# A change to a kernel

A Trainium2 kernel in Tile for eight cores. Each change is traced through the code before it is run; then its result is given, and at the end why.

## The inputs

From the reference program:

~~~python
D_MODEL = 1024
BATCH = 1
SEQ = 2048
DEPTH = 1
CHUNK = 64
POOL_WIDTH = D_MODEL // 2
POOL_WINDOWS = (2, 4, 8, 16)
N_POOL_GROUPS = len(POOL_WINDOWS)
POOL_GROUP = POOL_WIDTH // N_POOL_GROUPS
SB_WIDTH = D_MODEL - POOL_WIDTH
SB_HEAD_DIM = 64
SB_HEADS = SB_WIDTH // SB_HEAD_DIM
Q_BLOCK = 128
D_FF = 4 * D_MODEL
PLE_DIM = 256
IN_WIDTH = POOL_WIDTH + 3 * SB_WIDTH
EPS = 1e-6
kernel_name = "hybrid_pool_stickbreaking_block"
_drawn_inputs = setup_float32
def setup_float32(seed: int = 0) -> dict:
    key = jax.random.key(0)
    ks = jax.random.split(key, 20)
    f32 = jnp.float32
    def nrm(k, shape, fan_in):
        return jax.random.normal(k, shape, f32) * (fan_in ** -0.5)
    def gain(k, shape):
        return 1.0 + 0.05 * jax.random.normal(k, shape, f32)
    return {
        "x": jax.random.normal(ks[0], (BATCH, SEQ, D_MODEL), f32),
        "p": jax.random.normal(ks[1], (DEPTH, BATCH, SEQ, PLE_DIM), f32),
        "g_mix_pre": gain(ks[2], (DEPTH, D_MODEL)),
        "w_in": nrm(ks[3], (DEPTH, D_MODEL, IN_WIDTH), D_MODEL),
        "w_pool": nrm(ks[4], (DEPTH, N_POOL_GROUPS, POOL_GROUP, POOL_GROUP), POOL_GROUP),
        "pool_scale": gain(ks[5], (DEPTH, POOL_WIDTH)),
        "g_sb": gain(ks[6], (DEPTH, SB_WIDTH)),
        "w_out": nrm(ks[7], (DEPTH, D_MODEL, D_MODEL), D_MODEL),
        "g_mix_post": gain(ks[8], (DEPTH, D_MODEL)),
        "g_mlp_pre": gain(ks[9], (DEPTH, D_MODEL)),
        "w_up": nrm(ks[10], (DEPTH, D_MODEL, D_FF), D_MODEL),
        "w_down": nrm(ks[11], (DEPTH, D_FF, D_MODEL), D_FF),
        "g_mlp_post": gain(ks[12], (DEPTH, D_MODEL)),
        "w_ple_gate": nrm(ks[13], (DEPTH, D_MODEL, D_MODEL), D_MODEL),
        "w_ple_proj": nrm(ks[14], (DEPTH, PLE_DIM, D_MODEL), PLE_DIM),
        "g_ple": gain(ks[15], (DEPTH, D_MODEL)),
    }
def setup_float32(seed=0):
    import zlib
    import numpy as np
    out = dict(_drawn_inputs(seed))
    spreads = {}
    factors = {}
    for name, (base, spread) in spreads.items():
        noise = np.random.default_rng([zlib.crc32(name.encode()), seed]).standard_normal(out[name].shape)
        drawn = base * np.exp(spread * noise) if base else spread * noise
        out[name] = __import__('jax').numpy.asarray(drawn.astype(out[name].dtype))
    for name, factor in factors.items():
        out[name] = (out[name] * factor).astype(out[name].dtype)
    return out
def setup_inputs():
    return {k: jnp.asarray(v).astype(jnp.bfloat16) for k, v in setup_float32(0).items()}
~~~

## The kernel

This version passes the check below.

~~~python
import numpy as np
import ml_dtypes
import concourse.bass as bass
from concourse import mybir
BF = mybir.dt.bfloat16
F32 = mybir.dt.float32
AF = mybir.ActivationFunctionType
ALU = mybir.AluOpType
GROUPS = [list(range(8))]
EPS = 1e-6
WINDOWS = (2, 4, 8, 16)
def input_shard_spec():
    return {}
def _tables():
    stat = np.zeros((128, 256), np.float32)
    stat[:, :128] = np.eye(128)
    t = np.arange(128)
    stat[:, 128:] = np.where(t[None, :] < t[:, None], 0.0, -30000.0)
    i = np.arange(128)
    own = np.zeros((8, 128, 4, 128), np.float32)
    halo = np.zeros((8, 32, 2, 4, 128), np.float32)
    d = i[None, :] - i[:, None]
    hd = i[None, :] - (np.arange(16)[:, None] - 16)
    for r in range(8):
        for g, w in enumerate(WINDOWS):
            cnt = np.minimum(128 * r + i + 1, w)[None, :]
            own[r, :, g] = np.where((d >= 0) & (d < w), 1.0 / cnt, 0.0) - (d == 0)
            if r > 0:
                halo[r, :16, 0, g] = np.where(hd < w, 1.0 / w, 0.0)
            halo[r, 16:, 1, g] = np.where(hd < w, 1.0 / w, 0.0)
    bf = ml_dtypes.bfloat16
    return stat.astype(bf), own.reshape(8, 128, 512).astype(bf), halo.reshape(8, 32, 1024).astype(bf)
class Value:
    def __init__(self, *slots):
        self.slots, self.writers, self.users = slots, [], []
class Op:
    __slots__ = ("eng", "dur", "fn", "deps", "succ", "lat", "alloc", "vals", "rank", "level", "i", "start", "end", "inst")
class Plan:
    SYNC = 0.13
    WAIT = {"PE": 0.2, "ACT": 0.5, "DVE": 0.5, "POOL": 0.5, "DMA": 0.6}
    GREEDY = ("mm", "hn", "h2T", "tmp", "gs")
    def __init__(self, capacity, now, free):
        self.cap, self.now, self.free, self.ops, self.line = dict(capacity), now, dict(free), [], {}
        self.level = 0.0
    def op(self, eng, dur, fn, r=(), w=(), lat=0.0):
        o = Op()
        o.eng, o.dur, o.fn, o.lat, o.i, o.inst = eng, dur, fn, lat, len(self.ops), None
        o.level = self.level
        o.deps, o.alloc, o.vals, o.succ, o.rank = set(), [], [], [], None
        for v in r:
            o.deps.update(v.writers)
        for v in w:
            o.deps.update(v.writers)
            if v.slots and not v.writers:
                o.alloc.append(v)
                for s in v.slots:
                    self.line.setdefault(s, []).append(v)
        o.deps.discard(o)
        for v in set(r) | set(w):
            v.users.append(o)
            o.vals.append(v)
        for v in w:
            v.writers.append(o)
        self.ops.append(o)
        return o
    def schedule(self):
        for o in self.ops:
            for d in o.deps:
                d.succ.append(o)
        for o in reversed(self.ops):
            o.rank = o.dur + o.lat + max((u.rank + self.SYNC for u in o.succ), default=0.0)
        for o in self.ops:
            o.start = o.end = None
        used, held = {}, {}
        left = {}
        pending = {}
        for o in self.ops:
            pending.setdefault(o.eng, []).append(o)
            for v in o.vals:
                left[v] = left.get(v, 0) + 1
        prio = {o: o.rank + o.level for o in self.ops}
        for e in pending:
            pending[e].sort(key=lambda o: (-prio[o], o.i))
        free = {e: self.free.get(e, self.now) for e in pending}
        frees = []
        t, done, order = self.now, 0, []
        while done < len(self.ops):
            for f in [f for f in frees if f[0] <= t + 1e-9]:
                frees.remove(f)
                used[f[1]] -= 1
            progress = False
            for e in pending:
                if free[e] > t + 1e-9:
                    continue
                ahead = []
                for o in pending[e]:
                    if any(t0 - t < self.WAIT.get(e, 0.0) * o.dur and l >= o.level + 50 for t0, l in ahead):
                        continue
                    if any(d.end is None or d.end + d.lat + (self.SYNC if d.eng != e else 0.02) > t + 1e-9 for d in o.deps):
                        if all(d.end is not None for d in o.deps):
                            ahead.append((max(d.end + d.lat + (self.SYNC if d.eng != e else 0.02) for d in o.deps), o.level))
                        continue
                    if any(used.get(s, 0) >= self.cap.get(s, 1) or (s not in self.GREEDY and self.line[s][0] is not v) for v in o.alloc for s in v.slots):
                        continue
                    for v in o.alloc:
                        for s in v.slots:
                            used[s] = used.get(s, 0) + 1
                            self.line[s].remove(v)
                    o.start, o.end = t, t + o.dur
                    free[e] = o.end
                    pending[e].remove(o)
                    order.append(o)
                    done += 1
                    progress = True
                    for v in o.vals:
                        left[v] -= 1
                        held[v] = max(held.get(v, 0.0), o.end + o.lat)
                        if left[v] == 0:
                            for s in v.slots:
                                frees.append((held[v] + self.SYNC, s))
                    break
            if not progress:
                nxt = [f[0] for f in frees] + [x for x in free.values() if x > t + 1e-9]
                for e in pending:
                    for o in pending[e]:
                        if all(d.end is not None for d in o.deps):
                            r = max([d.end + d.lat + (self.SYNC if d.eng != e else 0.02) for d in o.deps] or [0.0])
                            if r > t + 1e-9:
                                nxt.append(r)
                nxt = [x for x in nxt if x > t + 1e-9]
                if not nxt:
                    for e in pending:
                        for o in pending[e][:6]:
                            print(e, o.i, o.fn.__qualname__.split(".")[-2:], o.fn.__code__.co_firstlineno, o.dur, [d.i for d in o.deps if d.end is None], [s for v in o.alloc for s in v.slots], [v.slots for v in o.alloc], [self.line[s][0] is v for v in o.alloc for s in v.slots])
                    print(used)
                assert nxt, "no step can run"
                t = min(nxt)
        return order
def kernel(tc, ins, outs):
    nc = tc.nc
    x, p, out = ins["x"], ins["p"], outs[0]
    stat_np, own_np, halo_np = _tables()
    stat_d = nc.inline_tensor(stat_np, name="stat_tab")
    own_d = nc.inline_tensor(own_np, name="own_tab")
    halo_d = nc.inline_tensor(halo_np, name="halo_tab")
    pid = nc.sync.partition_id()
    from contextlib import ExitStack
    with ExitStack() as st:
        cst = st.enter_context(tc.sbuf_pool(name="cst", bufs=1))
        wk = st.enter_context(tc.sbuf_pool(name="wk", bufs=1))
        big = st.enter_context(tc.sbuf_pool(name="big", bufs=1))
        ps = st.enter_context(tc.psum_pool(name="ps", bufs=1))
        SLOT = 8192
        def place(slot, shape, dt, name, byte=0, bufs=1):
            return big.tile(shape, dt, name=name, tag=name, bufs=bufs, offset=slot * SLOT + byte)
        def psum(shape, dt, tag):
            bufs = {"z": 2, "tr": 1, "o": 1, "acc0": 1, "acc1": 1, "mm": 2}[tag]
            return ps.tile(shape, dt, name=tag, tag=tag, bufs=bufs)
        SY = mybir.DependencyInfo(mybir.DependencyClass.Sync, mybir.DependencyReason.DATA)
        def behind(load, inst):
            tc.add_manual_dep(load.ins, inst.ins.name, SY, reason="keeps the DMA queues short for an exchange")
        mh = cst.tile([128, 8], F32, name="mh")
        zero = cst.tile([128, 1], F32, name="zero")
        nc.gpsimd.memset(zero[:], 0.0)
        nc.gpsimd.memset(mh[:], -0.5)
        warm = cst.tile([128, 1], F32, name="warm")
        nc.scalar.activation(warm[:], zero[:], AF.Sigmoid)
        xt = [cst.tile([128, 1024], BF, name=f"x{T}") for T in range(2)]
        xh = place(4, [32, 1024], BF, "xh", 6144)
        for T in range(2):
            nc.sync.dma_start(out=xt[T][:], in_=x[0, bass.ds(pid * 128 + 1024 * T, 128), :])
        stat = cst.tile([128, 256], BF, name="stat")
        nc.scalar.dma_start(out=stat[:], in_=stat_d[:, :])
        ident = stat[:, 0:128]
        dmask = stat[:, 128:256]
        grow = cst.tile([24, 128], BF, name="grow")
        nc.scalar.dma_start(out=grow[0:8, :], in_=ins["g_mix_pre"][0].rearrange("(k p) -> k p", p=128))
        nc.scalar.dma_start(out=grow[8:16, :], in_=ins["g_mlp_pre"][0].rearrange("(k p) -> k p", p=128))
        nc.scalar.dma_start(out=grow[16:20, :], in_=ins["g_sb"][0].rearrange("(k p) -> k p", p=128))
        nc.scalar.dma_start(out=grow[20:24, :], in_=ins["pool_scale"][0].rearrange("(k p) -> k p", p=128))
        w_in = ins["w_in"][0].rearrange("(k p) n -> p k n", p=128)
        w_up = ins["w_up"][0].rearrange("(k p) n -> p k n", p=128)
        w_dn = ins["w_down"][0].rearrange("(f j p) n -> f p j n", p=128, j=4)
        w_gt = ins["w_ple_gate"][0].rearrange("(k p) n -> p k n", p=128)
        win = []
        def load_win(lo, slot):
            w = place(slot, [128, 8, 512], BF, f"win{slot}")
            nc.sync.dma_start(out=w[:], in_=w_in[:, :, lo:lo + 512])
            win.append(w)
        load_win(512, 0)
        load_win(1024, 1)
        nc.sync.dma_start(out=xh[0:16, :], in_=x[0, bass.ds((pid * 128 + 2032) % 2048, 16), :])
        nc.sync.dma_start(out=xh[16:32, :], in_=x[0, bass.ds(pid * 128 + 1008, 16), :])
        load_win(1536, 2)
        load_win(0, 3)
        Mo = [place(7, [128, 512], BF, f"Mo{T}", 3072 + 1024 * T) for T in range(2)]
        Mh = place(7, [32, 2, 512], BF, "Mh", 5120)
        wpool = cst.tile([128, 4, 128], BF, name="wpool")
        pt = [None, None]
        gbc = {}
        for n in ("g_mix_post", "g_mlp_post"):
            gbc[n] = cst.tile([128, 1024], BF, name=n)
        wout = place(8, [128, 8, 1024], BF, "wout")
        w_ot = ins["w_out"][0].rearrange("(k p) n -> p k n", p=128)
        rqk = [cst.tile([128, 8, 2, 128], BF, name=f"rqk{T}") for T in range(2)]
        rv = [cst.tile([128, 8, 64], BF, name=f"rv{T}") for T in range(2)]
        ro = [cst.tile([128, 8, 64], BF, name=f"ro{T}") for T in range(2)]
        def rsq(ms, w=1, scale2=None):
            rs = wk.tile([128, 8], F32, name="rs", tag="rs", bufs=6)[0:ms.shape[0], 0:w]
            nc.gpsimd.tensor_scalar(out=rs, in0=ms, scalar1=EPS, scalar2=None, op0=ALU.add)
            nc.gpsimd.tensor_tensor(out=rs, in0=rs, in1=mh[0:ms.shape[0], 0:w], op=ALU.pow)
            return rs
        def square(src, n, scale, ms):
            junk = wk.tile([128, 1024], BF, name="junk", tag="junk", bufs=1)
            nc.scalar.activation(junk[0:src.shape[0], 0:n], src, AF.Square, scale=scale, accum_out=ms)
        def msq():
            return wk.tile([128, 2], F32, name="ms", tag="ms", bufs=6)
        hnT = place(4, [128, 8, 288], BF, "hnT")
        hh = place(7, [128, 8, 32], BF, "hh", 7168)
        mqk = [place(5, [64, 8, 2, 128], BF, f"mqk{T}", 4096 * T) for T in range(2)]
        mv = [place(6, [128, 8, 64], BF, f"mv{T}", 6144 + 1024 * T) for T in range(2)]
        gT = cst.tile([128, 24], F32, name="gT")
        def norm(src, P):
            ms = msq()
            square(src, 1024, 1.0 / 32, ms[0:P, 0:1])
            rs = rsq(ms[0:P, 0:1])
            hn = wk.tile([128, 1024], BF, name="hn", tag="hn", bufs=2)
            nc.vector.tensor_scalar(out=hn[0:P, :], in0=src, scalar1=rs, scalar2=None, op0=ALU.mult)
            return hn
        def norm_T(hn, P, dst, tag="tr"):
            tp = psum([128, 8, 128], BF, tag)
            for k in range(8):
                nc.tensor.transpose(tp[:, k, 0:P], hn[0:P, k * 128:(k + 1) * 128], ident[0:P, 0:P])
            for (lo, n, d) in dst:
                nc.vector.tensor_tensor(out=d, in0=tp[:, :, lo:lo + n], in1=gT[:, 0:8].unsqueeze(2).to_broadcast([128, 8, n]), op=ALU.mult)
            return tp
        colA = (16, 160)
        dd = {}
        def qk(T, c, half=None):
            c0 = colA[T]
            if half != 1:
                dd["qk", T, c] = psum([128, 4, 128], F32, "mm")
            q4 = dd["qk", T, c]
            for h in range(4) if half is None else (2 * half, 2 * half + 1):
                for k in range(8):
                    nc.tensor.matmul(q4[:, h, :], lhsT=win[c][:, k, h * 128:(h + 1) * 128], rhs=hnT[:, k, c0:c0 + 128], start=(k == 0), stop=(k == 7))
        def qk_evac(T, c):
            q4 = dd["qk", T, c]
            mv_ = mqk[T][:, :, c, :].rearrange("p (j g) t -> p g j t", g=2)
            nc.vector.tensor_copy(mv_[:, 0], q4[0:64])
            nc.scalar.copy(mv_[:, 1], q4[64:128])
        def vproj(T, half=None):
            c0 = colA[T]
            if half != 1:
                dd["v", T] = psum([128, 512], F32, "mm")
            v = dd["v", T]
            for k in range(8) if half is None else range(4 * half, 4 * half + 4):
                nc.tensor.matmul(v[:], lhsT=hnT[:, k, c0:c0 + 128], rhs=win[2][:, k, :], start=(k == 0), stop=(k == 7))
        def v_evac(T):
            v = dd["v", T]
            nc.vector.tensor_copy(mv[T][:], v[:].rearrange("p (h c) -> p h c", h=8))
        om = [cst.tile([128, 8, 64], BF, name=f"om{T}") for T in range(2)]
        def send_qk(cc, T, sem):
            i1 = cc.remote_dma_broadcast_einops(rqk[T][0:64].rearrange("p s c t -> p s (c t)"), mqk[T][:].rearrange("p s c t -> p s (c t)"), remote_sem=sem, rearrange="R p S f -> S p R f")
            cc.wait_inc(sem, i1, acquire=[rqk[T][:]])
        def send_v(cc, T, sem):
            i2 = cc.remote_dma_broadcast_einops(rv[T][:], mv[T][:], remote_sem=sem, rearrange="R p S f -> S p R f")
            cc.wait_inc(sem, i2, acquire=[rv[T][:]])
        def send_o(cc, T, sem):
            i2 = cc.remote_dma_broadcast_einops(ro[T][:], om[T][:], remote_sem=sem, rearrange="R p S f -> S p R f")
            cc.wait_inc(sem, i2, acquire=[ro[T][:]])
        E_ = mybir.EngineType
        st.enter_context(tc.manual_schedule(engines={E_.PE, E_.Activation, E_.DVE, E_.Pool, E_.SP}))
        H = (slice(0, 512), slice(512, 1024))
        ypT = cst.tile([128, 4, 256], BF, name="ypT")
        us = [place(7, [128, 512], BF, f"us{T}", 1024 * T) for T in range(2)] + [place(7, [32, 512], BF, "ush", 2048)]
        e = [cst.tile([128, 1024], BF, name=f"e{T}") for T in range(2)]
        ht = [cst.tile([128, 1024], F32, name=f"h{T}") for T in range(2)]
        srs = [cst.tile([128, 1], F32, name=f"srs{T}") for T in range(2)]
        ob = [[cst.tile([128, 512], BF, name=f"ob0{n}") for n in range(2)], [place(12 + n, [128, 512], BF, f"ob1{n}") for n in range(2)]]
        hnA = norm(xt[0][:], 128)
        hnB = norm(xt[1][:], 128)
        for T in range(2):
            nc.gpsimd.memset(rqk[T][64:128, :, :, :], 0.0)
        gp = psum([128, 24], BF, "tr")
        nc.tensor.transpose(gp[:], grow[:], ident[0:24, 0:24])
        nc.vector.tensor_copy(gT[:], gp[:])
        norm_T(hnA, 128, [(0, 128, hnT[:, :, 16:144])])
        cms = {}
        cms["m1"] = tc.collective(replica_groups=GROUPS, sems=4, shared_outs=[rqk[0][:], rqk[1][:], rv[0][:], rv[1][:]])
        cc1 = cms["c1"] = cms["m1"].__enter__()
        qk(0, 0)
        qk_evac(0, 0)
        norm_T(hnB, 128, [(0, 128, hnT[:, :, 160:288])])
        qk(0, 1)
        qk_evac(0, 1)
        send_qk(cc1, 0, cc1.sems[0])
        vproj(0)
        v_evac(0)
        send_v(cc1, 0, cc1.sems[1])
        cap = {"z": 2, "tr": 1, "o": 1, "acc0": 1, "acc1": 1, "mm": 2, "R": 4, "a": 4, "aT": 2, "os": 2, "hn": 2, "h2T": 2, "relu": 2, "mT": 3, "tmp": 2, "gs": 2}
        pl = Plan(cap, 26.3, {"DMA": 28.5, "POOL": 28.3})
        op, V = pl.op, Value
        PE, ACT, DVE, POOL, DMA = "PE", "ACT", "DVE", "POOL", "DMA"
        MM = 1.0 / 1950
        def ready(t, *slots):
            v = V(*slots)
            o = op("X%d" % len(pl.ops), 0.0, lambda: None, w=[v])
            o.lat = max(0.0, t - pl.now)
            return v
        class Box:
            pass
        QK, RV = [ready(28.9), None], [ready(30.5), None]
        WIN = [ready(20.0, "s0"), ready(21.0, "s1"), ready(23.8, "s2"), ready(27.0, "s3")]
        HNT, XH, MQK, MV = ready(20.0, "s4"), ready(21.0), V("s5"), V()
        S6, S7 = ready(0.0, "s6"), ready(0.0, "s7")
        def dma(nbytes_us, fn, r=(), w=()):
            return op(DMA, nbytes_us, fn, r=r, w=w, lat=1.6)
        def start(out_, in_):
            return nc.sync.dma_start(out=out_, in_=in_)
        MO, WP, GM, GL, WO = V(), V(), V(), V(), [V("s8"), V("s9")]
        def ld_m():
            start(Mo[0][:], own_d[bass.ds(pid, 1), :, :].rearrange("o p c -> (o p) c"))
            start(Mo[1][:], own_d[1, :, :])
            return start(Mh[:].rearrange("p a b -> p (a b)"), halo_d[bass.ds(pid, 1), :, :].rearrange("o p c -> (o p) c"))
        dma(1.0, ld_m, r=[S7], w=[MO])
        dma(0.75, lambda: start(wpool[:], ins["w_pool"][0].rearrange("g c d -> c g d")), w=[WP])
        dma(0.8, lambda: start(gbc["g_mix_post"][:], ins["g_mix_post"][0, :].partition_broadcast(128)), w=[GM])
        dma(0.8, lambda: start(gbc["g_mlp_post"][:], ins["g_mlp_post"][0, :].partition_broadcast(128)), w=[GL])
        for h in range(4):
            dma(1.6, lambda h=h: start(wout[:, 2 * h:2 * h + 2, :], w_ot[:, 2 * h:2 * h + 2, :]), w=[WO[h // 2]])
        def sq(src, n, scale, ms, r, w):
            return op(ACT, 0.1 + 0.09 + n / 1200 + 0.05, lambda: square(src(), n, scale, ms()), r=r, w=w)
        pl.level = 900.0
        def proj_b(c):
            q4 = V("mm")
            for h in range(2):
                op(PE, 2048 * MM, lambda h=h: qk(1, c, h), r=[WIN[c], HNT], w=[q4])
            def ev0():
                v = mqk[1][:, :, c, :].rearrange("p (j g) t -> p g j t", g=2)
                return nc.vector.tensor_copy(v[:, 0], dd["qk", 1, c][0:64])
            def ev1():
                v = mqk[1][:, :, c, :].rearrange("p (j g) t -> p g j t", g=2)
                return nc.scalar.copy(v[:, 1], dd["qk", 1, c][64:128])
            x0, x1 = V(), V()
            op(DVE, 0.6, ev0, r=[q4, MQK], w=[x0])
            op(ACT, 0.48, ev1, r=[q4, MQK], w=[x1])
            return [x0, x1]
        op("X", 0.0, lambda: None, w=[MQK])
        xs = proj_b(0) + proj_b(1)
        def exchange(cost, fn, r, w):
            t = V()
            op(POOL, 1.0, fn, r=r, w=[t], lat=0.2)
            for v in r:
                pass
            return op(DMA, cost, lambda: None, r=[t], w=w, lat=1.3)
        QK[1], RV[1] = V(), V()
        tq, tv = V(), V()
        exchange(0.75, lambda: send_qk(cc1, 1, cc1.sems[2]), xs + [MQK], [QK[1]])
        vp = V("mm")
        for h in range(2):
            op(PE, 2048 * MM, lambda h=h: vproj(1, h), r=[WIN[2], HNT], w=[vp])
        op(DVE, 0.6, lambda: v_evac(1), r=[vp, S6], w=[MV])
        exchange(0.4, lambda: send_v(cc1, 1, cc1.sems[3]), [MV, QK[1], S6], [RV[1]])
        pl.level = 800.0
        HS, HR, HN, HP, HH = V(), V(), V("hn"), V("mm"), V()
        bh = Box()
        def h1():
            bh.ms = msq()
            square(xh[:], 1024, 1.0 / 32, bh.ms[0:32, 0:1])
        def h2():
            bh.rs = rsq(bh.ms[0:32, 0:1])
        def h3():
            bh.hn = wk.tile([128, 1024], BF, name="hn", tag="hn", bufs=2)
            return nc.vector.tensor_scalar(out=bh.hn[0:32, :], in0=xh[:], scalar1=bh.rs, scalar2=None, op0=ALU.mult)
        def h4():
            bh.tp = norm_T(bh.hn, 32, [], "mm")
        def h5():
            return nc.vector.tensor_tensor(out=hh[:], in0=bh.tp[:, :, 0:32], in1=gT[:, 0:8].unsqueeze(2).to_broadcast([128, 8, 32]), op=ALU.mult)
        op(ACT, 1.05, h1, r=[XH, HNT], w=[HS])
        op(POOL, 0.8, h2, r=[HS], w=[HR])
        op(DVE, 0.4, h3, r=[HR, XH, HNT], w=[HN])
        op(PE, 0.25, h4, r=[HN], w=[HP])
        op(DVE, 0.35, h5, r=[HP, S7], w=[HH])
        US = [V() for _ in range(3)]
        def u_proj(b, h):
            lo, n = ((16, 128), (160, 128), (0, 32))[b]
            if h == 0:
                dd["ups", b] = psum([128, 512], F32, "mm")
            u = dd["ups", b]
            for k in range(4 * h, 4 * h + 4):
                l = hnT[:, k, lo:lo + n] if b < 2 else hh[:, k, :]
                nc.tensor.matmul(u[0:n, :], lhsT=l, rhs=win[3][:, k, :], start=(k == 0), stop=(k == 7))
            dd["u", b] = u[0:n, :]
        for b in range(3):
            up_ = V("mm")
            for h in range(2):
                op(PE, 2048 * MM, lambda b=b, h=h: u_proj(b, h), r=[WIN[3], HNT, HH, S7] if b == 2 else [WIN[3], HNT], w=[up_])
            op(ACT, 0.48, lambda b=b: nc.scalar.copy(us[b][:], dd["u", b]), r=[up_, S7], w=[US[b]])
        YP = [V(), V()]
        def pool_win(T):
            d = psum([128, 4, 128], F32, "mm")
            for g in range(4):
                cs = slice(g * 128, (g + 1) * 128)
                nc.tensor.matmul(d[:, g, :], lhsT=us[T][:, cs], rhs=Mo[T][:, cs], start=True, stop=False)
                nc.tensor.matmul(d[:, g, :], lhsT=us[2][:, cs], rhs=Mh[:, T, cs], start=False, stop=True)
            dd["d", T] = d
        def pool_evac(T):
            dd[T] = wk.tile([128, 4, 128], BF, name="dpool", tag="dpool", bufs=2)
            return nc.vector.tensor_copy(dd[T][:], dd["d", T][:])
        def pool_mm(T):
            y = psum([128, 4, 128], F32, "mm")
            for g in range(4):
                nc.tensor.matmul(y[:, g, :], lhsT=wpool[:, g, :], rhs=dd[T][:, g, :], start=True, stop=True)
            dd["y", T] = y
        def y_evac(T):
            return nc.vector.tensor_tensor(out=ypT[:, :, T * 128:(T + 1) * 128], in0=dd["y", T][:], in1=gT[:, 20:24].unsqueeze(2).to_broadcast([128, 4, 128]), op=ALU.mult)
        for T in range(2):
            a_, b_, c_ = V("mm"), V(), V("mm")
            op(PE, 1.6, lambda T=T: pool_win(T), r=[US[T], US[2], MO, S7], w=[a_])
            op(DVE, 0.6, lambda T=T: pool_evac(T), r=[a_], w=[b_])
            op(PE, 0.3, lambda T=T: pool_mm(T), r=[b_, WP], w=[c_])
            op(DVE, 0.6, lambda T=T: y_evac(T), r=[c_], w=[YP[T]])
        osm, mso = {}, [cst.tile([128, 8], F32, name=f"mso{T}") for T in range(2)]
        ends = ({4: 8, 0: 4}, {4: 8, 0: 4})
        OM, RO = [[], []], [V(), V()]
        FIRST = {}
        def attention(T):
            ob_, OV = Box(), None
            for r in reversed(range(8)):
                prev = None
                for Tk, nb in [(T, r + 1)] + ([(0, 8)] if T else []):
                    prev = piece(T, r, Tk, nb, prev, T == 0 or Tk == 0)
                q = prev
                if r in ends[T]:
                    batch(T, r, ends[T][r], q)
        ocur = {}
        def piece(T, r, Tk, nb, prev, last):
            b, n = Box(), nb * 128
            b.prev, b.T, b.r = prev, T, r
            b.tag = "acc0" if T == 0 and r % 2 == 0 else "tr"
            b.Rv, b.av, b.tv, b.aTv = V("R"), V("a"), V(b.tag), V("aT")
            def tile_R():
                b.R = wk.tile([128, 1025], F32, name="R", tag="R", bufs=4)
            def one():
                tile_R()
                return nc.gpsimd.memset(b.R[:, n:n + 1], 1.0)
            if prev is None:
                op(POOL, 0.05, one, w=[b.Rv])
            sigs = []
            for ci, c0 in enumerate(reversed(range(0, nb, 4))):
                c1 = min(c0 + 4, nb)
                w = (c1 - c0) * 128
                has = prev is None and c1 == nb
                zv = V("z")
                bz = Box()
                def zf(c0=c0, c1=c1, w=w, has=has, bz=bz):
                    bz.z = psum([128, 512], F32, "z")
                    nc.tensor.matmul(bz.z[:, 0:w], lhsT=rqk[T][:, r, 0, :], rhs=rqk[Tk][:, c0:c1, 1, :], start=True, stop=not has)
                    if has:
                        nc.tensor.matmul(bz.z[:, w - 128:w], lhsT=ident, rhs=dmask, start=False, stop=True)
                def sf(c0=c0, w=w, bz=bz, ci=ci):
                    if ci == 0 and prev is not None:
                        tile_R()
                    return nc.scalar.activation(b.R[:, c0 * 128:c0 * 128 + w], bz.z[:, 0:w], AF.Sigmoid, scale=-0.125)
                op(PE, (w + 128 * has) * MM + 0.05, zf, r=[QK[T], QK[Tk]], w=[zv])
                op(ACT, 0.06 + w / 1200, sf, r=[zv], w=[b.Rv])
            def scan():
                if prev is not None:
                    nc.vector.tensor_copy(b.R[:, n:n + 1], prev.R[:, 0:1])
                v = b.R[:, 0:n][:, ::-1]
                return nc.vector.tensor_tensor_scan(out=v, data0=v, data1=zero[:].to_broadcast([128, n]), initial=1.0 if prev is None else b.R[:, n:n + 1], op0=ALU.mult, op1=ALU.add)
            op(DVE, 0.06 + n / 480 + (0.13 if prev is not None else 0), scan, r=[b.Rv] + ([prev.Rv] if prev is not None else []), w=[b.Rv])
            def sub():
                b.a = wk.tile([128, 1024], BF, name="a", tag="a", bufs=4)
                return nc.gpsimd.tensor_tensor(out=b.a[:, 0:n], in0=b.R[:, 1:n + 1], in1=b.R[:, 0:n], op=ALU.subtract)
            op(POOL, 0.14 + n * 2.1 / 1000, sub, r=[b.Rv], w=[b.av])
            def tr():
                b.tp = psum([128, 8, 128], BF, b.tag)
                for j in range(nb):
                    nc.tensor.transpose(b.tp[:, j, :], b.a[:, j * 128:(j + 1) * 128], ident)
            def cp():
                b.aT = wk.tile([128, 8, 128], BF, name="aT", tag="aT", bufs=2)
                return nc.scalar.copy(b.aT[:, 0:nb, :], b.tp[:, 0:nb, :])
            op(PE, nb * 128 * MM + 0.06, tr, r=[b.av], w=[b.tv])
            op(ACT, 0.06 + n / 1200, cp, r=[b.tv], w=[b.aTv])
            if prev is None and (r == 7 or r + 1 in ends[T]):
                ocur["v"], ocur["b"] = V("o"), Box()
                ocur["b"].new = True
            ov, ob_ = ocur["v"], ocur["b"]
            lo = max(x for x in ends[T] if x <= r)
            b.ov, b.ob = ov, ob_
            def av():
                if ob_.new:
                    ob_.o, ob_.new = psum([128, 4, 64], F32, "o"), False
                for j in range(nb):
                    nc.tensor.matmul(ob_.o[:, r - lo, :], lhsT=b.aT[:, j, :], rhs=rv[Tk][:, j, :], start=prev is None and j == 0, stop=last and j == nb - 1)
            op(PE, nb * 64 * MM + 0.03, av, r=[b.aTv, RV[Tk]], w=[ov])
            return b
        def batch(T, lo, hi, q):
            os_, b, s_, m_, r_ = V("os"), Box(), V(), V(), V()
            om_ = V()
            def n1():
                b.os = wk.tile([128, 4, 64], F32, name="os", tag="os", bufs=2)
                return nc.vector.tensor_copy(b.os[:, 0:hi - lo, :], q.ob.o[:, 0:hi - lo, :])
            def n2():
                for r in range(lo, hi):
                    square(b.os[:, r - lo, :], 64, 0.125, mso[T][:, r:r + 1])
            def n3():
                b.rs = rsq(mso[T][:, lo:hi], hi - lo)
            def n4():
                return nc.vector.tensor_tensor(out=om[T][:, lo:hi, :], in0=b.os[:, 0:hi - lo, :], in1=b.rs.unsqueeze(2).to_broadcast([128, hi - lo, 64]), op=ALU.mult)
            op(DVE, 0.34, n1, r=[q.ov], w=[os_])
            op(ACT, 0.27 * (hi - lo), n2, r=[os_], w=[m_])
            op(POOL, 0.3 + 0.28 + 0.19 * (hi - lo), n3, r=[m_], w=[r_])
            op(DVE, 0.36, n4, r=[r_, os_], w=[om_])
            OM[T].append(om_)
        pl.level = 1000.0
        attention(0)
        E2 = V()
        def open_e2():
            cms["m1"].__exit__(None, None, None)
            cms["m2"] = tc.collective(replica_groups=GROUPS, sems=2, shared_outs=[ro[0][:], ro[1][:]])
            cms["c2"] = cms["m2"].__enter__()
        op(POOL, 0.4, open_e2, r=[RV[1], QK[1]], w=[E2])
        exchange(0.4, lambda: send_o(cms["c2"], 0, cms["c2"].sems[0]), OM[0] + [E2], [RO[0]])
        pl.level = 700.0
        attention(1)
        def last_o():
            send_o(cms["c2"], 1, cms["c2"].sems[1])
            cms["m2"].__exit__(None, None, None)
        exchange(0.4, last_o, OM[1] + [E2, RO[0]], [RO[1]])
        pl.level = 0.0
        EE = [V(), V()]
        def ple(T):
            b = Box()
            tp_, pT_, pe_, ms_, rs_ = V("z"), V(), [V("z"), V("z")], V(), V()
            def f1():
                b.tp = psum([128, 2, 128], BF, "z")
                for k in range(2):
                    nc.tensor.transpose(b.tp[:, k, :], pt[T][:, k * 128:(k + 1) * 128], ident)
            def f2():
                b.pT = place(2, [128, 2, 128], BF, f"pT{T}", 7168 + 512 * T)
                return nc.vector.tensor_copy(b.pT[:], b.tp[:])
            def f3(n):
                if n == 0:
                    b.ms = msq()
                    b.pe = [None, None]
                b.pe[n] = psum([128, 512], F32, "z")
                for k in range(2):
                    nc.tensor.matmul(b.pe[n][:], lhsT=b.pT[:, k, :], rhs=dd["wple"][:, k, H[n]], start=(k == 0), stop=(k == 1))
            def f4(n):
                square(b.pe[n][:], 512, 1.0 / 32, b.ms[:, n:n + 1])
            def f5():
                nc.gpsimd.tensor_tensor(out=b.ms[:, 0:1], in0=b.ms[:, 0:1], in1=b.ms[:, 1:2], op=ALU.add)
                b.rs = rsq(b.ms[:, 0:1])
            def f6(n):
                return nc.vector.scalar_tensor_tensor(out=e[T][:, H[n]], in0=b.pe[n][:], scalar=b.rs, in1=gbc["g_ple"][:, H[n]], op0=ALU.mult, op1=ALU.mult)
            op(PE, 0.2, f1, r=[PL], w=[tp_])
            op(DVE, 0.22, f2, r=[tp_, PL], w=[pT_])
            for n in range(2):
                op(PE, 0.55, lambda n=n: f3(n), r=[pT_, PL], w=[pe_[n]])
                op(ACT, 0.6, lambda n=n: f4(n), r=[pe_[n]], w=[ms_])
            op(POOL, 1.0, f5, r=[ms_], w=[rs_])
            for n in range(2):
                op(DVE, 0.68, lambda n=n: f6(n), r=[rs_, pe_[n], PL], w=[EE[T]])
        def resid(T, accf, accv, msf, msv, gname, gv, base, basev, s=None, sv=()):
            c = Box()
            m_, r_, h_, hb_ = V(), V(), [V(), V()], V("hn")
            tm = [V("tmp"), V("tmp")]
            def r1():
                ms = msf()
                c.m1 = wk.tile([128, 1], F32, name="m1", tag="m1", bufs=4)
                i = nc.vector.tensor_scalar(out=c.m1[:], in0=ms[:, 1:2], scalar1=ms[:, 0:1], scalar2=1.0, op0=ALU.add, op1=ALU.mult)
                if s is not None:
                    i = nc.vector.tensor_scalar(out=c.m1[:], in0=c.m1[:], scalar1=s, scalar2=s, op0=ALU.mult, op1=ALU.mult)
                return i
            def r2():
                c.rs = rsq(c.m1[:])
            def r2b():
                c.rs2 = wk.tile([128, 1], F32, name="m1", tag="m1", bufs=4)
                i = nc.vector.tensor_mul(c.rs2[:], c.rs, s)
                c.rs = c.rs2[:]
                return i
            def r3(n):
                if n == 0:
                    c.tmp = [None, None]
                c.tmp[n] = wk.tile([128, 512], F32, name="tmp", tag="tmp", bufs=2)
                return nc.vector.scalar_tensor_tensor(out=c.tmp[n][:], in0=accf(n)[:], scalar=c.rs, in1=gbc[gname][:, H[n]], op0=ALU.mult, op1=ALU.mult)
            def r4(n):
                return nc.vector.tensor_add(ht[T][:, H[n]], c.tmp[n][:], base[:, H[n]])
            def r5(n):
                if n == 0:
                    c.hb = wk.tile([128, 1024], BF, name="hn", tag="hn", bufs=2)
                return nc.scalar.copy(c.hb[:, H[n]], ht[T][:, H[n]])
            op(DVE, 0.15 if s is None else 0.35, r1, r=[msv, *sv], w=[m_])
            op(POOL, 0.8, r2, r=[m_], w=[r_])
            if s is not None:
                op(DVE, 0.1, r2b, r=[r_, *sv], w=[r_])
            for n in range(2):
                op(DVE, 0.68, lambda n=n: r3(n), r=[r_, accv[n], gv], w=[tm[n]])
                op(DVE, 0.62, lambda n=n: r4(n), r=[tm[n], *basev], w=[h_[n]])
                op(ACT, 0.54, lambda n=n: r5(n), r=[h_[n]], w=[hb_])
            return c, h_, hb_
        def tpose(T, c, hb_, gcol):
            b, hT_ = Box(), V("h2T")
            tv_ = [V("mm"), V("mm")]
            def t1(n):
                if n == 0:
                    b.tp = [None, None]
                b.tp[n] = psum([128, 8, 128], BF, "mm")
                for k in range(4):
                    nc.tensor.transpose(b.tp[n][:, k, :], c.hb[:, (4 * n + k) * 128:(4 * n + k + 1) * 128], ident)
            def t2(n):
                if n == 0:
                    b.hT = wk.tile([128, 8, 128], BF, name="h2T", tag="h2T", bufs=2)
                ks = slice(4 * n, 4 * n + 4)
                if gcol is None:
                    if n == 0:
                        return nc.scalar.copy(b.hT[:, ks, :], b.tp[n][:, 0:4, :])
                    return nc.vector.tensor_copy(b.hT[:, ks, :], b.tp[n][:, 0:4, :])
                return nc.vector.tensor_tensor(out=b.hT[:, ks, :], in0=b.tp[n][:, 0:4, :], in1=gT[:, gcol + 4 * n:gcol + 4 * n + 4].unsqueeze(2).to_broadcast([128, 4, 128]), op=ALU.mult)
            for n in range(2):
                op(PE, 0.33, lambda n=n: t1(n), r=[hb_], w=[tv_[n]])
                if gcol is None and n == 0:
                    op(ACT, 0.5, lambda n=n: t2(n), r=[tv_[n]], w=[hT_])
                else:
                    op(DVE, 0.62, lambda n=n: t2(n), r=[tv_[n]], w=[hT_])
            return b, hT_
        def mix(T):
            b = Box()
            tp_, ys_, ms_ = V("mm"), V(), V()
            accv = [V("acc0"), V("acc1")] if T == 0 else [V("z"), V("z")]
            def f1():
                b.tp = psum([128, 4, 128], BF, "mm")
                rof = ro[T][:].rearrange("p h c -> p (h c)")
                for k in range(4):
                    nc.tensor.transpose(b.tp[:, k, :], rof[:, k * 128:(k + 1) * 128], ident)
            def f2():
                b.ysT = wk.tile([128, 4, 128], BF, name="ysT", tag="ysT")
                return nc.vector.tensor_tensor(out=b.ysT[:], in0=b.tp[:], in1=gT[:, 16:20].unsqueeze(2).to_broadcast([128, 4, 128]), op=ALU.mult)
            def f3(n, h):
                if n == 0 and h == 0:
                    b.acc, b.ms = [None, None], msq()
                if h == 0:
                    b.acc[n] = psum([128, 512], F32, (f"acc{n}", "z")[T])
                for k in range(4 * h, 4 * h + 4):
                    l = ypT[:, k, T * 128:(T + 1) * 128] if k < 4 else b.ysT[:, k - 4, :]
                    nc.tensor.matmul(b.acc[n][:], lhsT=l, rhs=wout[:, k, H[n]], start=(k == 0), stop=(k == 7))
            def f4(n):
                square(b.acc[n][:], 512, 1.0 / 32, b.ms[:, n:n + 1])
            op(PE, 0.33, f1, r=[RO[T]], w=[tp_])
            op(DVE, 0.62, f2, r=[tp_], w=[ys_])
            for n in range(2):
                for h in range(2):
                    op(PE, 2048 * MM, lambda n=n, h=h: f3(n, h), r=[YP[T], WO[h], ys_, RO[T]], w=[accv[n]])
                op(ACT, 0.6, lambda n=n: f4(n), r=[accv[n]], w=[ms_])
            c, h_, hb_ = resid(T, lambda n: b.acc[n], accv, lambda: b.ms, ms_, "g_mix_post", GM, xt[T], [])
            sm, sv = V(), V()
            def f5():
                b.ms2 = msq()
                square(ht[T][:], 1024, 1.0 / 32, b.ms2[:, 0:1])
            def f6():
                nc.gpsimd.tensor_scalar(out=srs[T][:], in0=b.ms2[:, 0:1], scalar1=EPS, scalar2=None, op0=ALU.add)
                nc.gpsimd.tensor_tensor(out=srs[T][:], in0=srs[T][:], in1=mh[:, 1:2], op=ALU.pow)
            op(ACT, 1.05, f5, r=h_, w=[sm])
            op(POOL, 0.8, f6, r=[sm], w=[sv])
            t, tv = tpose(T, c, hb_, 8)
            return t, tv, h_, sv
        WT = {}
        def load_up(fc, slot, *more):
            v = V(*((f"s{slot}",) + more))
            def f(h):
                if h == 0:
                    WT["u", v] = place(slot, [128, 8, 512], BF, f"u{fc}_{slot}")
                return start(WT["u", v][:, 4 * h:4 * h + 4, :], w_up[:, 4 * h:4 * h + 4, fc * 512:(fc + 1) * 512])
            for h in range(2):
                dma(1.6, lambda h=h: f(h), w=[v])
            return v
        def load_dn(fc, slot):
            v = V(f"s{slot}")
            def f(h):
                if h == 0:
                    WT["d", v] = place(slot, [128, 4, 1024], BF, f"d{fc}_{slot}")
                return start(WT["d", v][:, 2 * h:2 * h + 2, :], w_dn[fc][:, 2 * h:2 * h + 2, :])
            for h in range(2):
                dma(1.6, lambda h=h: f(h), w=[v])
            return v
        turn = []
        def mlp(T, order, weights, t, tv, h_, sv):
            b, accv, ms_ = Box(), [V("acc0"), V("acc1")], V()
            n_ = len(order)
            state = []
            def up(i):
                q, mv_, rl, mt = Box(), V("mm"), V("relu"), V("mT")
                wu = weights[order[i]][0]
                def f(half):
                    if half == 0:
                        q.m = psum([128, 4, 128], F32, "mm")
                    w = WT["u", wu]
                    for j in (0, 1) if half == 0 else (2, 3):
                        for k in range(8):
                            nc.tensor.matmul(q.m[:, j, :], lhsT=w[:, k, j * 128:(j + 1) * 128], rhs=t.hT[:, k, :], start=(k == 0), stop=(k == 7))
                def g():
                    q.r = wk.tile([128, 4, 128], BF, name="relu", tag="relu", bufs=2)
                    return nc.scalar.activation(q.r[:], q.m[:], AF.Relu)
                def g2():
                    q.mT = wk.tile([128, 4, 128], BF, name="mT", tag="mT", bufs=3)
                    return nc.vector.tensor_mul(q.mT[:], q.r[:], q.r[:])
                for half in range(2):
                    op(PE, 2048 * MM, lambda half=half: f(half), r=[tv, wu] + turn, w=[mv_])
                turn[:] = [mv_]
                op(ACT, 0.5, g, r=[mv_], w=[rl])
                op(DVE, 0.36, g2, r=[rl], w=[mt])
                return q, mt
            def down(i, q, mt):
                wd = weights[order[i]][1]
                lastf = i == n_ - 1
                def f(half):
                    if i == 0 and half == 0:
                        b.acc, b.ms = [psum([128, 512], F32, f"acc{n}") for n in range(2)], msq()
                    w = WT["d", wd]
                    pairs = [(j, half) for j in range(4)] if lastf else [(j, n) for j in (2 * half, 2 * half + 1) for n in range(2)]
                    for j, n in pairs:
                        nc.tensor.matmul(b.acc[n][:], lhsT=q.mT[:, j, :], rhs=w[:, j, H[n]], start=(i == 0 and j == 0), stop=(lastf and j == 3))
                for half in range(2):
                    op(PE, 2048 * MM, lambda half=half: f(half), r=[mt, wd], w=[accv[half]] if lastf else accv)
                    if lastf:
                        op(ACT, 0.6, lambda half=half: square(b.acc[half][:], 512, 1.0 / 32, b.ms[:, half:half + 1]), r=[accv[half]], w=[ms_])
            ups = [up(0)]
            for i in range(n_):
                if i + 1 < n_:
                    ups.append(up(i + 1))
                down(i, *ups[i])
            return resid(T, lambda n: b.acc[n], accv, lambda: b.ms, ms_, "g_mlp_post", GL, ht[T], h_, s=srs[T][:], sv=[sv])
        def gate(T, wg, c, hb_, h_, after):
            t, tv = tpose(T, c, hb_, None)
            def half(n):
                b, gv, gs_, ov = Box(), V("mm"), V("gs"), V()
                def f1():
                    b.g = psum([128, 512], F32, "mm")
                    w = WT["u", wg[n]]
                    for k in range(8):
                        nc.tensor.matmul(b.g[:], lhsT=t.hT[:, k, :], rhs=w[:, k, :], start=(k == 0), stop=(k == 7))
                def f2():
                    b.gs = wk.tile([128, 512], BF, name="gs", tag="gs", bufs=2)
                    return nc.scalar.activation(b.gs[:], b.g[:], AF.Sigmoid)
                def f3():
                    nc.vector.tensor_mul(b.gs[:], b.gs[:], e[T][:, H[n]])
                    return nc.vector.tensor_add(ob[T][n][:], b.gs[:], ht[T][:, H[n]])
                op(PE, 4096 * MM, f1, r=[tv, wg[n]], w=[gv])
                op(ACT, 0.5, f2, r=[gv], w=[gs_])
                op(DVE, 1.0, f3, r=[gs_, EE[T], h_[n]], w=[ov])
                after(n, ov)
            half(0)
            half(1)
        WA = {}
        for fc, (su, sd) in enumerate(((10, 11), (12, 13), (0, 1), (2, 3), (4, 5), (6, 7), (10, 11), (12, 13))):
            WA[fc] = (load_up(fc, su), load_dn(fc, sd))
        pl.level = 1000.0
        tA = mix(0)
        pl.level = 0.0
        cA, hA, hbA = mlp(0, list(range(8)), WA, *tA)
        pl.level = 700.0
        tB = mix(1)
        pl.level = 0.0
        wg = []
        for n in range(2):
            v = V(f"s{n}")
            def f(n=n, v=v):
                WT["u", v] = place(n, [128, 8, 512], BF, f"gt{n}")
                return start(WT["u", v][:], w_gt[:, :, n * 512:(n + 1) * 512])
            dma(3.18, f, w=[v])
            wg.append(v)
        WB = dict(WA)
        WB[0] = (load_up(0, 8), load_dn(0, 9))
        WB[1] = (load_up(1, 12), load_dn(1, 13))
        WB[2] = (load_up(2, 10), load_dn(2, 11))
        cB, hB, hbB = mlp(1, [7, 6, 5, 4, 3, 0, 1, 2], WB, *tB)
        PL = V("s2")
        def ld_ple():
            for T in range(2):
                pt[T] = place(2, [128, 256], BF, f"pt{T}", 6144 + 512 * T)
                start(pt[T][:], p[0, 0, bass.ds(pid * 128 + 1024 * T, 128), :])
            dd["wple"] = place(2, [128, 2, 1024], BF, "wple")
            start(dd["wple"][:], ins["w_ple_proj"][0].rearrange("(k p) n -> p k n", p=128))
            gbc["g_ple"] = place(2, [128, 1024], BF, "gple", 4096)
            return start(gbc["g_ple"][:], ins["g_ple"][0, :].partition_broadcast(128))
        dma(2.8, ld_ple, w=[PL])
        ple(0)
        ple(1)
        gat = [[None, None], [None, None]]
        GV = [[V("s4"), V("s5")], [V("s6"), V("s7")]]
        E3 = V()
        def open_e3():
            for T in range(2):
                for n in range(2):
                    gat[T][n] = place(4 + 2 * T + n, [128, 8, 512], BF, f"gat{T}{n}")
            cms["m3"] = tc.collective(replica_groups=GROUPS, sems=4, shared_outs=[gat[T][n][:] for T in range(2) for n in range(2)])
            cms["c3"] = cms["m3"].__enter__()
        op(POOL, 0.4, open_e3, r=[RO[1]], w=[E3] + GV[0] + GV[1])
        done = []
        def send_out(T, n, ov):
            def f():
                cc = cms["c3"]
                sem = cc.sems[2 * T + n]
                i2 = cc.remote_dma_broadcast_einops(gat[T][n][:], ob[T][n][:], remote_sem=sem, repeat="R p f -> S p R f")
                cc.wait_inc(sem, i2, acquire=[gat[T][n][:]])
            v = V()
            exchange(2.91, f, [ov, E3], [v])
            dma(3.15, lambda: start(out[0, T * 1024:(T + 1) * 1024, H[n]].rearrange("(r p) c -> p r c", p=128), gat[T][n][:]), r=[v, GV[T][n]], w=[V()])
        pl.level = -500.0
        gate(0, wg, cA, hbA, hA, lambda n, ov: send_out(0, n, ov))
        pl.level = 0.0
        gate(1, wg, cB, hbB, hB, lambda n, ov: send_out(1, n, ov))
        order = pl.schedule()
        order.sort(key=lambda o: (o.start, o.i))
        gates = []
        for o in order:
            i = o.fn()
            o.inst = i
            if o.eng == DMA and i is not None:
                g = [x for x in gates if x.end <= o.start - 2.0]
                if g:
                    behind(i, max(g, key=lambda x: x.end).inst)
            elif i is not None and o.eng in (ACT, DVE):
                gates.append(o)
        cms["m3"].__exit__(None, None, None)
~~~

## The check

Each version is built for the chip and then run in the instruction-level simulator with its race detector on. The run must end, and the outputs must be finite and agree with the reference within bounds. A version can fail by a data race, a semaphore race, a deadlock, NaN or inf, wrong values, a read of memory that it has not written, or a refusal by the build. The simulator fills memory that was never written with NaN and refuses most reads of bytes that still belong to an earlier tile. Tile gives a tile its slot at its first write; tiles of one tag take their slots in the order in which the code first writes them, while other ready work may be reordered; a deadlock over slots is found when the kernel is built.

## Change 1, to the kernel above

~~~diff
--- before.py
+++ after.py
@@ -2,6 +2,7 @@
 import ml_dtypes
 import concourse.bass as bass
 from concourse import mybir
+from concourse.libnrt import PhysicalAddress, get_dma_mask_from_physical, logical_to_physical_core_id
 BF = mybir.dt.bfloat16
 F32 = mybir.dt.float32
 AF = mybir.ActivationFunctionType
@@ -800,15 +801,24 @@
             cms["c3"] = cms["m3"].__enter__()
         op(POOL, 0.4, open_e3, r=[RO[1]], w=[E3] + GV[0] + GV[1])
         done = []
+        def store(out_, in_):
+            with tc.If(pid == 0):
+                nc.sync.dma_start(out=out_, in_=in_)
         def send_out(T, n, ov):
             def f():
                 cc = cms["c3"]
                 sem = cc.sems[2 * T + n]
-                i2 = cc.remote_dma_broadcast_einops(gat[T][n][:], ob[T][n][:], remote_sem=sem, repeat="R p f -> S p R f")
-                cc.wait_inc(sem, i2, acquire=[gat[T][n][:]])
+                for arm in tc.SwitchCoreId([mybir.EngineType.Pool], n=128):
+                    me = arm.logical % 8
+                    phys = [logical_to_physical_core_id(arm.logical - me + r, node_id_4=arm.node_id_4, trn_type="TRN2") for r in range(8)]
+                    masks = [get_dma_mask_from_physical(q, phys[0]) for q in phys]
+                    pa = PhysicalAddress.from_phys(phys[0], node_id=arm.node_id_4)
+                    cc.remote_dma(gat[T][n][:, me, :], ob[T][n][:], remote_sem=sem, pid=pa.pnc, routing_id=pa.rid, dma_engine_mask=masks[me])
+                    if me == 0:
+                        cc.wait_inc(sem, sum(m.bit_count() for m in masks), acquire=[gat[T][n][:]])
             v = V()
-            exchange(2.91, f, [ov, E3], [v])
-            dma(3.15, lambda: start(out[0, T * 1024:(T + 1) * 1024, H[n]].rearrange("(r p) c -> p r c", p=128), gat[T][n][:]), r=[v, GV[T][n]], w=[V()])
+            exchange(0.7, f, [ov, E3], [v])
+            dma(3.15, lambda: store(out[0, T * 1024:(T + 1) * 1024, H[n]].rearrange("(r p) c -> p r c", p=128), gat[T][n][:]), r=[v, GV[T][n]], w=[V()])
         pl.level = -500.0
         gate(0, wg, cA, hbA, hA, lambda n, ov: send_out(0, n, ov))
         pl.level = 0.0
~~~

### Trace

1. The hunks, in order.
 - Hunk 1 imports `PhysicalAddress`, `get_dma_mask_from_physical`, `logical_to_physical_core_id`. It touches no buffer.
 - Hunk 2a adds `store`, a `nc.sync.dma_start` under `tc.If(pid == 0)`. It touches `out` and `gat[T][n]`.
 - Hunk 2b replaces the broadcast of `ob[T][n]` by a 128-arm `tc.SwitchCoreId` on Pool. Each arm issues one `cc.remote_dma` into `gat[T][n][:, me, :]`, raising `cc.sems[2 * T + n]`; `cc.wait_inc` is in arms with `me == 0` only.
 - Hunk 2c drops the planned cost from 2.91 to 0.7 and calls `store` instead of `start`.

2. The imports. Each name is used in `send_out`, and `bit_count` is called on what `get_dma_mask_from_physical` returns, so an integer is expected. The library bodies are left out, so their signatures cannot be confirmed from the printed lines.

3. Shapes of the new transfer. `gat[T][n]` is `[128, 8, 512]` bf16, 8192 bytes per partition, in slot `4 + 2 * T + n`. `gat[T][n][:, me, :]` is `[128, 512]`: 1024 bytes at byte `1024 * me`. The source `ob[T][n]` is `[128, 512]` bf16. For `me` = 0 the bytes are 0..1023, for `me` = 3 they are 3072..4095, for `me` = 7 they are 7168..8191. The eight writes are disjoint and fill the tile. Both ends are SBUF, which a DMA reaches.

4. Does the row order still match the store? `rearrange("(r p) c -> p r c", p=128)` puts index r at rows `T * 1024 + 128 * r`. Core `pid` loads `x[0, pid * 128 + 1024 * T ...]`, so its block belongs at r = `pid`. With `me = arm.logical % 8` and the group `list(range(8))`, `me` equals the rank for logical cores 0..7. The index `[:, me, :]` closes it.

5. Who receives? `pid=pa.pnc, routing_id=pa.rid` comes from `phys[0]`, and `phys[r]` is the physical core of logical `arm.logical - me + r`. For logical 5: `me` = 5, base 0, target is core 0 of the group. For logical 0 the target is itself. All eight cores therefore write into core 0's `gat`, and cores 1..7 receive nothing.

6. Does core 0 count the right increments? Sender `me` uses `masks[me]`, the mask from `phys[me]` to `phys[0]`. The wait is for `sum(m.bit_count() for m in masks)` over all eight senders. If every engine in a mask posts one increment, the total is reached only when all eight transfers have landed. The Trainium skill explains that a DMA's semaphore counts the engines finishing independently and that only the full count means that all data has landed; the sum is that full count. Whether `remote_dma` posts exactly one per mask bit is in unseen code, though the sum is written to match it.

7. Can different increments meet one wait? `cc.sems[2 * T + n]` gives 0, 1, 2, 3 for the four sends; `sems=4` is what `open_e3` asks for. In this collective each semaphore takes one round of eight senders and one wait, so no second round of the collective can fill the count early.

8. Do cores 1..7 wait for something that never comes? Their arms have no `wait_inc`, and their semaphores receive no increment since all `pid` targets are core 0. Nothing waits, nothing is left over. Core 0 waits for all senders, and apart from the handshake of the collective none of the senders waits on core 0, so no cycle of cores forms.

9. Is the receiving tile ready when a peer writes? Slots s4..s7 earlier hold weights. `open_e3` first places `gat` and passes it in `shared_outs`; its op writes `GV[0] + GV[1]`, and the plan gives those slots only after the weights' users. Each send has `E3` in its reads, so it follows the opening on Pool. The handshake itself is in `tc.collective` and serves the replaced broadcast through the same `cc`; whether `remote_dma` takes it likewise is not printed.

10. Does anything on cores 1..7 read their unfilled `gat`? The only reader is `store`, under `tc.If(pid == 0)`. On those cores the branch is not taken, so no unwritten bytes are read. On core 0 the read follows `wait_inc(..., acquire=[gat[T][n][:]])`, which names the whole tile. The Pool-to-SP ordering is Tile's, through that acquire.

11. Is `pid` valid in `tc.If`? `pid = nc.sync.partition_id()` is a value of the sync engine and the guarded instruction is `nc.sync.dma_start`, so the condition sits on the engine that branches. An `If` block is scheduled as a unit; one DMA is inside, with no `Else`.

12. `store` returns nothing, where `start` returned the instruction. In the final loop, `if o.eng == DMA and i is not None` then skips `behind`, and the `elif` also fails. The dropped edge only keeps queues short, by its own reason string. `o.inst` stays None, but `gates` collects only ACT and DVE ops, so no None instance is dereferenced.

13. Cost 0.7 instead of 2.91 moves the sends' planned ends and so the order of stores among SP loads. Can a store ahead of a load block a cycle? A store depends on the sends, which depend on `ob` and the opening; `order` respects every dependency in the plan, so a load placed behind a store is not a predecessor of it on that core. Across cores, only core 0 waits, and the others run the same emitted order without waiting on that point. No slot is added either.

14. Lifetime of the source: `ob0{n}` are constants, and `ob1{n}` lie in slots 12 and 13, after the weights. No later op writes them, so a send still in flight on cores 1..7 meets no overwrite.

15. The remaining question is `out` on cores 1..7. Before, every core stored all 2048 rows. Now only core 0 does, over T = 0, 1 and n = 0, 1, which covers rows 0..2047 and columns 0..1023. If the check reads every core's copy, seven are unwritten and NaN. The printed lines do not say which copy is compared. The guard and the single-target sends fit together as a deliberate gather to one core.

16. Weighing. No race, count or index fault was found. The riskiest new access is core 0's read of `gat[T][n]` after seven remote writers, closed by `cc.wait_inc(sem, sum(m.bit_count() for m in masks), acquire=[gat[T][n][:]])`. The open risks are unwritten `out` copies on other cores (NaN) and a builder refusal of the switch or the branch. A pass is forecast, with moderate confidence.

Verdict before the run: it passes the check (chance of passing: 66 in 100).

### Result

The version passed the check.

## Why change 1 passed

A near version read memory that it had not written, or went out of bounds:

~~~text
concourse.bass_interp.WorkerFailure: Worker process crashed during simulation: 4 (exit code 1), 5 (exit code 1), 6 (exit code 1), 8 (exit code 1)
Worker 4 raised RuntimeError: Attempt to read data for sbuf tensor gat00_2043 (id: 258) accessed memory that's potentially conflicting with
- u4_4_687 (line 156, id: 109)
(The other workers' errors are in this exception's `raised`, and on stderr.)
~~~

From that version to this one:

~~~diff
--- before.py
+++ after.py
@@ -802,4 +802,7 @@
         op(POOL, 0.4, open_e3, r=[RO[1]], w=[E3] + GV[0] + GV[1])
         done = []
+        def store(out_, in_):
+            with tc.If(pid == 0):
+                nc.sync.dma_start(out=out_, in_=in_)
         def send_out(T, n, ov):
             def f():
@@ -816,5 +819,5 @@
             v = V()
             exchange(0.7, f, [ov, E3], [v])
-            dma(3.15, lambda: start(out[0, T * 1024:(T + 1) * 1024, H[n]].rearrange("(r p) c -> p r c", p=128), gat[T][n][:]), r=[v, GV[T][n]], w=[V()])
+            dma(3.15, lambda: store(out[0, T * 1024:(T + 1) * 1024, H[n]].rearrange("(r p) c -> p r c", p=128), gat[T][n][:]), r=[v, GV[T][n]], w=[V()])
         pl.level = -500.0
         gate(0, wg, cA, hbA, hA, lambda n, ov: send_out(0, n, ov))
~~~

The easiest place to break was the read of `gat[T][n]` on the cores that now receive nothing. Every sender takes `pid=pa.pnc, routing_id=pa.rid` from `phys[0]`, so only the group's first core has its eight 1024-byte slices filled. On the other cores the four slots still hold MLP weights: up-projection in slots 4 and 6, down-projection in 5 and 7.

The near version's run shows this. Its store was the unguarded `start(out[0, ...], gat[T][n][:])`, and worker 4 stopped reading `gat00_2043` over `u4_4_687`: slot 4 serves both `gat00` and the weight loaded as `u4_4`. The message does not print the reading instruction; the store is the only reader of `gat` in the code. The printed version differs by `store` alone, whose `with tc.If(pid == 0):` keeps that read off the cores without data.

On core 0 the read is held by `acquire=[gat[T][n][:]]`. The `wait_inc` in the arm here holds no engine; it declares the count, and a reader after the join waits for the largest count over the arms. Core 0's own arm declares the sum of the eight masks' bits. The join pads every arm that declared less up to the largest count, so cores 1 to 7, whose arms declare nothing, meet it without any sender. The rule on stale bytes comes from the check's description and the message.

The trace in hindsight. The forecast was right. Step 10 decided it: the only reader of `gat` stands under the guard, and cores 1 to 7 do not take it.

Step 8 says "Core 0 waits for all senders", and step 13 "only core 0 waits". No engine is held by `cc.wait_inc` itself; core 0's store waits for the count, and announced counts are waited for at the kernel's end. Step 8 also says of cores 1 to 7 that "their semaphores receive no increment" and "Nothing waits". No peer raises those semaphores, but the join pads their count, and the kernel's end waits for it; the padding meets that wait. The conclusion, no cycle, stands.

The pass settles, for the simulator, the doubts left open in steps 2, 6, 9 and 15: the helpers' signatures, one increment per mask bit, the handshake for `remote_dma`, and that seven unwritten copies of `out` do not fail this check. Those four rested on lines not printed. On a chip, not run.

To carry over. When a broadcast becomes a gather to one core, list every reader of the receiving tile and check that cores receiving nothing skip it, and that the reader's acquired count is the sum over all senders.
